# A change to a kernel

A Trainium2 kernel in Tile. Each change is traced through the code before it is run; then its result is given, and at the end why.

## The inputs

From the reference program:

~~~python
D_MODEL = 1024
BATCH = 1
SEQ = 1024
DEPTH = 2
GRID_W = 64
N_HEADS = 16
N_KV_HEADS = 4
HEAD_DIM = D_MODEL // N_HEADS
GROUP = N_HEADS // N_KV_HEADS
Q_BLOCK = 128
ROPE_THETA = 10000.0
ATTN_QKV = N_HEADS * HEAD_DIM + 2 * N_KV_HEADS * HEAD_DIM
GLA_HEADS = 4
GLA_DK = D_MODEL // 2 // GLA_HEADS
GLA_DV = D_MODEL // GLA_HEADS
GLA_QK = GLA_HEADS * GLA_DK
GLA_V = GLA_HEADS * GLA_DV
GATE_RANK = 16
GATE_TAU = 16.0
GLA_CHUNK = 64
GLA_IN = 2 * GLA_QK + 2 * GLA_V + 2 * GATE_RANK
D_FF = 4 * D_MODEL
N_MIXERS = 2
N_ATTN = (DEPTH + 1) // 2
N_GLA = DEPTH // 2
EPS = 1e-6
kernel_name = 'hybrid_gqa_axialrope_bigla_sqrelu'
_drawn_inputs = setup_inputs
def setup_inputs(seed: int = 0) -> dict:
    key = jax.random.key(seed)
    ks = jax.random.split(key, 16)
    nrm = lambda k, shape, fan_in: jax.random.normal(k, shape, jnp.float32) * (fan_in ** -0.5)
    gain = lambda k, shape: 1.0 + 0.05 * jax.random.normal(k, shape, jnp.float32)
    return {
        'x': jax.random.normal(ks[0], (BATCH, SEQ, D_MODEL), jnp.float32),
        'norm_mix': gain(ks[1], (DEPTH, D_MODEL)),
        'norm_mlp': gain(ks[2], (DEPTH, D_MODEL)),
        'attn_w_qkv': nrm(ks[3], (N_ATTN, D_MODEL, ATTN_QKV), D_MODEL),
        'attn_q_norm': gain(ks[4], (N_ATTN, HEAD_DIM)),
        'attn_k_norm': gain(ks[5], (N_ATTN, HEAD_DIM)),
        'attn_w_o': nrm(ks[6], (N_ATTN, N_HEADS * HEAD_DIM, D_MODEL), N_HEADS * HEAD_DIM),
        'gla_w_in': nrm(ks[7], (N_GLA, D_MODEL, GLA_IN), D_MODEL),
        'gla_w_gate_up': nrm(ks[8], (N_GLA, 2, GATE_RANK, GLA_QK), GATE_RANK),
        'gla_b_gate': 0.1 * jax.random.normal(ks[9], (N_GLA, 2, GLA_QK), jnp.float32),
        'gla_out_norm': gain(ks[10], (N_GLA, GLA_DV)),
        'gla_w_o': nrm(ks[11], (N_GLA, GLA_V, D_MODEL), GLA_V),
        'mlp_w_in': nrm(ks[12], (DEPTH, D_MODEL, D_FF), D_MODEL),
        'mlp_w_out': nrm(ks[13], (DEPTH, D_FF, D_MODEL), D_FF),
        'final_norm': gain(ks[14], (D_MODEL,)),
    }
def setup_inputs(seed=0):
    import zlib
    import numpy as np
    out = dict(_drawn_inputs(seed))
    spreads = {}
    factors = {'attn_q_norm': 8.0, 'attn_k_norm': 8.0, 'gla_b_gate': 3.001, 'gla_out_norm': 2.938}
    for name, (base, spread) in spreads.items():
        noise = np.random.default_rng([zlib.crc32(name.encode()), seed]).standard_normal(out[name].shape)
        drawn = base * np.exp(spread * noise) if base else spread * noise
        out[name] = __import__('jax').numpy.asarray(drawn.astype(out[name].dtype))
    for name, factor in factors.items():
        out[name] = (out[name] * factor).astype(out[name].dtype)
    return out
~~~

## The kernel

This version passes the check below.

~~~python
from contextlib import ExitStack
from functools import partial
import concourse.bass as bass
import concourse.tile as tile
from concourse import mybir
from concourse.masks import make_identity
F32 = mybir.dt.float32
F32R = mybir.dt.float32r
AF = mybir.ActivationFunctionType
ALU = mybir.AluOpType
AX = mybir.AxisListType
PSUM = bass.MemoryType.PSUM
DRAM = bass.MemoryType.DRAM
P = 128
D = 1024
S = 1024
KT = D // P
HN = S // 2
HALF = (slice(0, HN), slice(HN, S))
EPS = 1e-6
FF = 4096
NFT = FF // P
FG = 2
NCH = S // P
TW = 132
LEAD = 22
LAG = 3
C_MIX0, C_MLP0, C_MIX1, C_MLP1, C_FIN, C_QA, C_QB, C_KA, C_KB, C_OUT, NCOL = 0, 8, 16, 24, 32, 40, 41, 42, 43, 44, 46
def trunk_kernel(tc, xT, wqk, wv, wo, win0, wout0, gqk, gv, gr, gz, gate, gwo, win1, wout1, cols, rope, cmat, yT):
    nc = tc.nc
    def pool_of(stack, name, bufs=1, side=None):
        return stack.enter_context(tc.tile_pool(name=name, bufs=bufs, side=side, reuse_waits="tile"))
    with ExitStack() as top:
        const = pool_of(top, "const")
        wraw = pool_of(top, "wraw", 2)
        wpool = pool_of(top, "wpool", 3)
        big = pool_of(top, "big", 16)
        tmp = pool_of(top, "tmp")
        psum = top.enter_context(tc.tile_pool(name="psum", bufs=1, space=PSUM))
        dram = top.enter_context(tc.tile_pool(name="dram", bufs=1, space=DRAM))
        nc.scalar.preload_act_table_set("natural_log_exp_and_others")
        colt = const.tile([P, NCOL], F32, name="colt")
        nc.sync.dma_start(out=colt, in_=cols)
        gneg = const.tile([P, NCOL], F32, name="gneg")
        nc.vector.tensor_scalar_mul(gneg, colt, -0.5)
        ident = const.tile([P, P], F32, name="ident")
        make_identity(nc, ident)
        ones_f = const.tile([P, P], F32, name="ones_f")
        nc.vector.memset(ones_f, 1.0)
        ones = const.tile([P, P], F32R, name="ones")
        nc.scalar.copy(out=ones, in_=ones_f)
        epst = const.tile([P, 1], F32, name="epst")
        nc.vector.memset(epst, EPS)
        PS_BUFS = {"a": 4, "b": 2, "c": 2}
        def bank(tag):
            return psum.tile([P, HN], F32, tag=tag, name="ps_" + tag, bufs=PS_BUFS[tag])
        def split(hi, lo, src, leng=None):
            nc.scalar.copy(out=hi, in_=src)
            (leng or nc.vector).tensor_tensor(out=lo, in0=src, in1=hi.bitcast(F32), op=ALU.subtract)
        def load_w(src, pool=None, tag="w"):
            raw = wraw.tile([P, D], F32, tag="raw", name="raw")
            nc.sync.dma_start(out=raw, in_=src)
            pl = pool or wpool
            wh = pl.tile([P, D], F32R, tag=tag + "h", name=tag + "h")
            wl = pl.tile([P, D], F32R, tag=tag + "l", name=tag + "l")
            split(wh, wl, raw)
            return wh, wl
        def mm3(ps, wh, wl, xh, xl, start, stop):
            nc.tensor.matmul(ps, wh, xh, start=start, stop=False)
            nc.tensor.matmul(ps, wh, xl, start=False, stop=False)
            nc.tensor.matmul(ps, wl, xh, start=False, stop=stop)
        def proj(tag, w, x, half):
            ps = bank(tag)
            for k in range(KT):
                ks = slice(k * P, k * P + P)
                mm3(ps, w[0][:, ks], w[1][:, ks], x[0][k][half], x[1][k][half], k == 0, k == KT - 1)
            return ps
        def halves(n):
            return [[None, None] for _ in range(n)]
        def newton(x, eps, out=None):
            r0 = tmp.tile([P, HN], F32, tag="rs_r", name="rs_r")
            nc.scalar.activation(out=r0, in_=x, func=AF.Ln, bias=epst)
            nc.scalar.activation(out=r0, in_=r0, func=AF.Exp, scale=-0.5)
            t = tmp.tile([P, HN], F32, tag="rs_t", name="rs_t")
            nc.vector.tensor_tensor(out=t, in0=r0, in1=r0, op=ALU.mult)
            nc.vector.scalar_tensor_tensor(out=t, in0=x, scalar=eps, in1=t, op0=ALU.add, op1=ALU.mult)
            out = t if out is None else out
            nc.vector.scalar_tensor_tensor(out=out, in0=t, scalar=-3.0, in1=r0, op0=ALU.add, op1=ALU.mult)
            return out
        class SumSquares:
            def __init__(self, eng):
                self.eng, self.acc = eng, None
            def add(self, part):
                sq = tmp.tile([P, HN], F32, tag="sq", name="sq", bufs=2)
                nc.scalar.activation(out=sq, in_=part, func=AF.Square)
                if self.acc is not None:
                    self.eng.tensor_tensor(out=sq, in0=self.acc, in1=sq, op=ALU.add)
                self.acc = sq
            def parts(self):
                ah = tmp.tile([P, HN], F32R, tag="sqh", name="sqh")
                al = tmp.tile([P, HN], F32R, tag="sql", name="sql")
                split(ah, al, self.acc)
                self.acc = ah, al
            def total(self, mat):
                if not isinstance(self.acc, tuple):
                    self.parts()
                ps = bank("c")
                nc.tensor.matmul(ps, mat, self.acc[0], start=True, stop=False)
                nc.tensor.matmul(ps, mat, self.acc[1], start=False, stop=True)
                return ps
            def rms(self, n, out=None):
                x = tmp.tile([P, HN], F32, tag="rs_x", name="rs_x")
                nc.scalar.activation(out=x, in_=self.total(ones), func=AF.Copy, scale=1.0 / n)
                return newton(x, EPS, out)
        def gain_split(h, g, xh, xl, k, half, sums):
            xh[k][half] = big.tile([P, HN], F32R, tag="hi", name="xh")
            xl[k][half] = big.tile([P, HN], F32R, tag="lo", name="xl")
            gk = colt[:, g + k : g + k + 1]
            nc.scalar.activation(out=xh[k][half], in_=h, func=AF.Copy, scale=gk)
            sums.add(h)
            nc.vector.scalar_tensor_tensor(out=xl[k][half], in0=h, scalar=gk, in1=xh[k][half].bitcast(F32), op0=ALU.mult, op1=ALU.subtract)
        def by_token(r, half, rt):
            ps = bank("c")
            for i in range(4):
                nc.tensor.transpose(ps[:, i * P : i * P + P], r[:, i * P : i * P + P], ident)
            nc.scalar.activation(out=rt[:, half * 4 : half * 4 + 4], in_=ps.rearrange("p (a b) -> p a b", b=P)[:, :, 0], func=AF.Copy, scale=-0.5)
        kv_dram = dram.tile([4, P, S], F32, name="kv_dram")
        q_dram = [dram.tile([4, P, S], F32, name=f"q_dram{t}") for t in range(4)]
        with ExitStack() as at:
            right = at.enter_context(ExitStack())
            ph0 = at.enter_context(ExitStack())
            pool = pool_of(ph0, "ph0")
            xh, xl, xr = halves(KT), halves(KT), halves(KT)
            rx = pool.tile([P, 2, HN], F32, name="rx")
            rx2 = pool.tile([P, 2, HN], F32, name="rx2")
            rt = const.tile([P, NCH], F32, name="rt")
            xstack = at.enter_context(ExitStack())
            xpool = pool_of(xstack, "xpool", 16)
            wk = [load_w(wqk[8])]
            for half in range(2):
                for k in range(KT):
                    xr[k][half] = xpool.tile([P, HN], F32, tag="xr", name="xr")
                    nc.sync.dma_start(out=xr[k][half], in_=xT[k][:, HALF[half]])
                if half == 0:
                    wk.append(load_w(wqk[9]))
            for half in range(2):
                sums = SumSquares(nc.vector)
                for k in range(KT):
                    gain_split(xr[k][half], C_MIX0, xh, xl, k, half, sums)
                sums.rms(D, rx[:, half])
                nc.scalar.activation(out=rx2[:, half], in_=rx[:, half], func=AF.Square, scale=0.0625)
                by_token(rx[:, half], half, rt)
            x = (xh, xl)
            xstack.close()
            apool = pool_of(right, "apool", side="right")
            va = apool.tile([P, NCH, 2, 3, 64], F32R, name="va")
            vb = apool.tile([P, NCH, 2, 3, 64], F32R, name="vb")
            kp = pool_of(right, "kp", 2, side="right")
            qps = [pool_of(right, "qp", 1, side="right")]
            sp = pool_of(right, "sp", 2, side="right")
            kst, q1, q2, mx = {}, {}, {}, {}
            def load_k(g):
                a = kp.tile([P, S], F32R, tag="k1", name="k1")
                b = kp.tile([65, S], F32R, tag="k2", name="k2")
                rows = slice(g * 32, g * 32 + 32)
                for i in range(4):
                    nc.sync.dma_start(out=a[i * 32 : i * 32 + 32].bitcast(F32), in_=kv_dram[i, rows])
                for i in range(2):
                    nc.sync.dma_start(out=b[i * 32 : i * 32 + 32].bitcast(F32), in_=kv_dram[i, rows])
                nc.scalar.activation(out=b[64:65], in_=a[64:65].bitcast(F32), func=AF.Copy, scale=0.0, bias=1.0)
                kst[g] = (a, b)
            def load_q(h):
                qp = qps[min(h % 3, 1)]
                a = qp.tile([P, S], F32R, tag="q1", name="q1")
                b = qp.tile([65, S], F32R, tag="q2", name="q2")
                src, rows = q_dram[h // 4], slice((h % 4) * 32, (h % 4) * 32 + 32)
                for i in range(4):
                    nc.sync.dma_start(out=a[i * 32 : i * 32 + 32].bitcast(F32), in_=src[i % 2, rows])
                for i in range(2):
                    nc.sync.dma_start(out=b[i * 32 : i * 32 + 32].bitcast(F32), in_=src[2 + i, rows])
                q1[h], q2[h] = a, b
                mx[h] = sp.tile([P, 16], F32, tag="mx", name="mx")
            def max_step(h, i):
                c, half = i // 2, i % 2
                ps = bank("b")
                nc.tensor.matmul(ps, q1[h][:, c * P : c * P + P], kst[h // 4][0][:, HALF[half]], start=True, stop=True)
                nc.vector.tensor_reduce(out=mx[h][:, half * 8 + c : half * 8 + c + 1], in_=ps, axis=AX.X, op=ALU.max, negate=True)
            def max_end(h):
                m = mx[h]
                nc.vector.tensor_tensor(out=m[:, :8], in0=m[:, :8], in1=m[:, 8:], op=ALU.min)
                pt = bank("b")
                nc.tensor.transpose(pt[:8, :P], m[:, :8], ident)
                row = sp.tile([8, P], F32R, tag="row", name="row")
                nc.scalar.copy(out=row, in_=pt[:8, :P])
                nc.sync.dma_start(out=q2[h][64:65].rearrange("p (a b) -> p a b", a=8).bitcast(F32), in_=row.bitcast(F32))
            tabs = pool.tile([P, 2, S], F32, name="tabs")
            blk = pool.tile([P, P], F32R, name="blk")
            nc.sync.dma_start(out=tabs, in_=rope[:, : 2 * S].rearrange("p (a b) -> p a b", a=2))
            blk_f = pool.tile([P, HN], F32, tag="t2", name="blk_f")[:, :P]
            nc.sync.dma_start(out=blk_f, in_=rope[:, 2 * S :])
            nc.scalar.copy(out=blk, in_=blk_f)
            def qk_tile(t, w=None):
                w = w or [load_w(wqk[2 * t]), load_w(wqk[2 * t + 1])]
                ga, gb = (C_KA, C_KB) if t == 4 else (C_QA, C_QB)
                for half in range(2):
                    pab = [proj("a", w[i], x, half) for i in range(2)]
                    rope_end()
                    sums = SumSquares(nc.vector)
                    for ps in pab:
                        sums.add(ps)
                    ab = []
                    for ps, g, nm in ((pab[0], ga, "qa"), (pab[1], gb, "qb")):
                        u = pool.tile([P, HN], F32, tag=nm, name=nm)
                        nc.scalar.activation(out=u, in_=ps, func=AF.Copy, scale=colt[:, g : g + 1])
                        ab.append(u)
                    sums.parts()
                    rope_late.append(partial(rotate, t, half, sums, *ab))
            rope_late = []
            def rope_end():
                if rope_late:
                    rope_late.pop()()
            def rotate(t, half, sums, a, b):
                sl = HALF[half]
                xq = tmp.tile([P, HN], F32, tag="rs_x", name="rs_x")
                nc.vector.tensor_tensor(out=xq, in0=sums.total(blk), in1=rx2[:, half], op=ALU.mult)
                r = newton(xq, EPS)
                nc.vector.tensor_tensor(out=r, in0=r, in1=rx[:, half], op=ALU.mult)
                cc, ss = tabs[:, 0, sl], tabs[:, 1, sl]
                for i, (u, v, op) in enumerate(((a, b, ALU.subtract), (b, a, ALU.add))):
                    t1 = pool.tile([P, HN], F32, tag="t1", name="t1", bufs=2)
                    t2 = pool.tile([P, HN], F32, tag="t2", name="t2")
                    (nc.gpsimd if i else nc.vector).tensor_tensor(out=t1, in0=u, in1=cc, op=ALU.mult)
                    nc.gpsimd.tensor_tensor(out=t2, in0=v, in1=ss, op=ALU.mult)
                    nc.vector.tensor_tensor(out=t1, in0=t1, in1=t2, op=op)
                    nc.vector.scalar_tensor_tensor(out=t1, in0=t1, scalar=(0.25 if t == 4 else 0.03125), in1=r, op0=ALU.mult, op1=ALU.mult)
                    hi = pool.tile([P, HN], F32R, tag=f"qo{i}", name="qoh")
                    lo = pool.tile([P, HN], F32R, tag=f"qo{2 + i}", name="qol")
                    split(hi, lo, t1)
                    dst = kv_dram if t == 4 else q_dram[t]
                    nc.sync.dma_start(out=dst[i, :, sl], in_=hi.bitcast(F32))
                    nc.sync.dma_start(out=dst[2 + i, :, sl], in_=lo.bitcast(F32))
            def v_tiles():
                wvv = [load_w(wv[i]) for i in range(2)]
                for c in range(NCH):
                    if c == 2:
                        rope_end()
                        ph0.close()
                    ps = bank("a")
                    half, cs = c // 4, slice((c % 4) * P, (c % 4) * P + P)
                    for k in range(KT):
                        ns = slice((k % 4) * 256, (k % 4) * 256 + 256)
                        mm3(ps[:, :256], xh[k][half][:, cs], xl[k][half][:, cs], wvv[k // 4][0][:, ns], wvv[k // 4][1][:, ns], k == 0, k == KT - 1)
                    pv = ps[:, :256].rearrange("p (a b d) -> p a b d", a=2, b=2)
                    for i in range(2):
                        nc.scalar.activation(out=va[:, c, i, ::2], in_=pv[:, i], func=AF.Copy, scale=rt[:, c : c + 1])
                        nc.vector.scalar_tensor_tensor(out=vb[:, c, i, ::2], in0=pv[:, i], scalar=rt[:, c : c + 1], in1=va[:, c, i, ::2].bitcast(F32), op0=ALU.mult, op1=ALU.subtract)
            qk_tile(4, wk)
            qk_tile(0)
            fill = ones_f[:, None, :64].to_broadcast([P, NCH * 2, 64])
            nc.gpsimd.tensor_copy(out=va[:, :, :, 1].rearrange("p c a d -> p (c a) d"), in_=fill)
            nc.gpsimd.tensor_scalar_mul(vb[:, :, :, 1].rearrange("p c a d -> p (c a) d"), fill, 0.0)
            qk_tile(1)
            qk_tile(2)
            qk_tile(3)
            load_k(0)
            load_q(0)
            for i in range(16):
                max_step(0, i)
            max_end(0)
            v_tiles()
            oh, ol = halves(KT), halves(KT)
            pp = pool_of(at, "pp", 4)
            qps.append(pool_of(at, "qp2", 2))
            queue = []
            def scores(h, half, c):
                g, cs, sl = h // 4, slice(c * P, c * P + P), HALF[half]
                ps = bank("a")
                nc.tensor.matmul(ps, kst[g][0][:, cs], q1[h][:, sl], start=True, stop=False)
                nc.tensor.matmul(ps, kst[g][1][:, cs], q2[h][:, sl], start=False, stop=True)
                p = pp.tile([P, HN], F32, tag="p", name="p", bufs=3)
                phh = pp.tile([P, HN], F32R, tag="ph", name="ph")
                pll = pp.tile([P, HN], F32R, tag="pl", name="pl")
                nc.scalar.activation(out=phh, in_=ps, func=AF.Exp)
                nc.scalar.activation(out=p, in_=ps, func=AF.Exp)
                (nc.vector if c % 2 == 0 else nc.gpsimd).tensor_tensor(out=pll, in0=p, in1=phh.bitcast(F32), op=ALU.subtract)
                queue.append((h, half, c, phh, pll))
            def values():
                h, half, c, phh, pll = queue.pop(0)
                g = h // 4
                if c == 0:
                    out_bank[0] = bank("c")
                po = out_bank[0]
                two = slice(g % 2, g % 2 + 2)
                mm3(po, va[:, c, g // 2, two].rearrange("p a d -> p (a d)"), vb[:, c, g // 2, two].rearrange("p a d -> p (a d)"),
                    phh, pll, c == 0, c == NCH - 1)
                if c < NCH - 1:
                    return
                if h % 2 == 0:
                    oh[h // 2][half] = big.tile([P, HN], F32R, tag="hi", name="oh")
                    ol[h // 2][half] = big.tile([P, HN], F32R, tag="lo", name="ol")
                dst_h, dst_l = oh[h // 2][half], ol[h // 2][half]
                r0 = tmp.tile([P, HN], F32, tag="rs_r", name="r0")
                tt = tmp.tile([P, HN], F32, tag="rs_t", name="tt")
                top_, bot = slice(0, 64), slice(64, P)
                orow, srow = (bot, top_) if g % 2 else (top_, bot)
                nc.scalar.activation(out=r0[srow], in_=po[srow], func=AF.Ln)
                nc.scalar.activation(out=r0[srow], in_=r0[srow], func=AF.Exp, scale=-1.0)
                nc.vector.tensor_tensor(out=tt[srow], in0=po[srow], in1=r0[srow], op=ALU.mult)
                nc.vector.scalar_tensor_tensor(out=tt[orow], in0=tt[srow], scalar=-2.0, in1=r0[srow], op0=ALU.add, op1=ALU.mult)
                nc.vector.scalar_tensor_tensor(out=r0[orow], in0=po[orow], scalar=-1.0, in1=tt[orow], op0=ALU.mult, op1=ALU.mult)
                rows = bot if h % 2 else top_
                nc.scalar.copy(out=dst_h[rows], in_=r0[orow])
                src = r0
                if rows != orow:
                    nc.scalar.copy(out=tt[rows], in_=r0[orow])
                    src = tt
                nc.vector.tensor_tensor(out=dst_l[rows], in0=src[rows], in1=dst_h[rows].bitcast(F32), op=ALU.subtract)
            out_bank = [None]
            unit = 16
            for step in range(256):
                h = step // 16
                scores(h, step // 8 % 2, step % 8)
                while unit < min(256, step + LEAD):
                    n, i = unit // 16, unit % 16
                    if i == 0:
                        if n % 4 == 0:
                            load_k(n // 4)
                        load_q(n)
                    max_step(n, i)
                    if i == 15:
                        max_end(n)
                    unit += 1
                if len(queue) > LAG:
                    values()
            while queue:
                values()
            right.close()
        h_dram = dram.tile([KT, P, S], F32, name="h_dram")
        def layer_rest(w, src, o, gcol, win, wout, last):
            with ExitStack() as ph:
                nn = pool_of(ph, "nn")
                hp = pool_of(ph, "hp")
                pool = pool_of(ph, "mlpp", 3)
                ht = halves(KT)
                x = halves(KT), halves(KT)
                rm = [None, None]
                def mid_norm(half, sums):
                    rm[half] = sums.rms(D, wpool.tile([P, HN], F32, tag="ro", name="rm", bufs=2))
                late = None
                for half in range(2):
                    sums = SumSquares(nc.vector if half else nc.gpsimd)
                    for m in range(KT):
                        if late and m == 4:
                            mid_norm(*late)
                        wm = load_w(w[m])
                        xr = nn.tile([P, HN], F32, tag="xn", name="xr", bufs=2)
                        nc.sync.dma_start(out=xr, in_=src[m][:, HALF[half]])
                        ps = proj("a", wm, o, half)
                        h = ht[m][half] = hp.tile([P, HN], F32, name=f"h{m}_{half}")
                        nc.vector.tensor_tensor(out=h, in0=ps, in1=xr, op=ALU.add)
                        gain_split(h, gcol, *x, m, half, sums)
                    late = half, sums
                w1, hid = {}, {}
                def hidden(f, half):
                    if half == 0:
                        w1[f] = load_w(win[f])
                        hid[f] = [pool.tile([P, S], F32R, tag=t, name=t) for t in ("hh", "hl")]
                    sl = HALF[half]
                    ps = proj("a", w1[f], x, half)
                    r = nn.tile([P, HN], F32, tag="xn", name="r", bufs=2)
                    nc.vector.scalar_tensor_tensor(out=r, in0=ps, scalar=0.0, in1=rm[half], op0=ALU.max, op1=ALU.mult)
                    sq = nn.tile([P, HN], F32, tag="r2", name="r2", bufs=2)
                    nc.scalar.activation(out=sq, in_=r, func=AF.Square, scale=0.5)
                    split(hid[f][0][:, sl], hid[f][1][:, sl], sq)
                todo = [(0, 0), (1, 0), (2, 0), (0, 1), (1, 1), (2, 1)] + [(f, half) for f in range(3, NFT) for half in range(2)]
                for f0 in range(0, NFT, FG):
                    while todo and todo[0][0] < f0 + FG or (f0 + FG - 1, 1) in todo:
                        if late and todo[0] == (0, 1):
                            mid_norm(*late)
                            late = None
                        hidden(*todo.pop(0))
                    ws = [load_w(wout[f], pool, "v") for f in range(f0, f0 + FG)]
                    final = f0 + FG == NFT
                    if final:
                        xo, ro = (halves(KT), halves(KT)), [None, None]
                    for half in range(2):
                        sl = HALF[half]
                        sums = SumSquares(nc.vector if last else nc.gpsimd)
                        for m in range(KT):
                            if final and half and m == 5 and not last:
                                norm_of(0, late)
                            ms = slice(m * P, m * P + P)
                            ps = bank("a" if final and m % 3 < 2 else "b")
                            for i in range(FG):
                                mm3(ps, ws[i][0][:, ms], ws[i][1][:, ms], hid[f0 + i][0][:, sl], hid[f0 + i][1][:, sl], i == 0, i == FG - 1)
                            h = ht[m][half]
                            nc.vector.tensor_tensor(out=h, in0=ps, in1=h, op=ALU.add)
                            if final and last:
                                sums.add(h)
                            elif final:
                                gain_split(h, C_MIX1, *xo, m, half, sums)
                                nc.sync.dma_start(out=h_dram[m][:, sl], in_=h)
                        early, late = late, sums
                        def norm_of(half, sums):
                            ro[half] = sums.rms(D, wpool.tile([P, HN], F32, tag="ro", name="ro", bufs=2))
                if last:
                    norm_of(0, early)
                    norm_of(1, late)
                    for half in range(2):
                        for k in range(KT):
                            h = ht[k][half]
                            nc.scalar.activation(out=h, in_=h, func=AF.Copy, scale=gneg[:, C_FIN + k : C_FIN + k + 1])
                            (nc.gpsimd if k % 3 == 2 else nc.vector).tensor_tensor(out=h, in0=h, in1=ro[half], op=ALU.mult)
                            nc.sync.dma_start(out=yT[k][:, HALF[half]], in_=h)
                return xo, ro, partial(norm_of, 1, late)
        x, rg, norm_end = layer_rest(wo, xT, (oh, ol), C_MLP0, win0, wout0, False)
        og_dram = dram.tile([2, KT, P, S], F32, name="og_dram")
        with ExitStack() as ph:
            xh, xl = x
            g1 = pool_of(ph, "g1")
            gc = pool_of(ph, "gc")
            g2 = pool_of(ph, "g2", 2)
            cm = gc.tile([P, 2 * TW + 2 * P], F32, name="cm")
            nc.sync.dma_start(out=cm, in_=cmat)
            tmat = cm[:, : 2 * TW].rearrange("p (d n) -> p d n", d=2)
            mask = cm[:, 2 * TW : 2 * TW + P].bitcast(mybir.dt.uint32)
            diag = cm[:, 2 * TW + P :]
            zt = gc.tile([33, S], F32, name="zt")
            rt = gc.tile([P, NCH], F32, name="rt")
            nc.vector.memset(zt[32:33], 1.0)
            def log_sigmoid(ps, out=None):
                e = g2.tile([P, HN], F32, tag="ls_e", name="ls_e")
                nc.scalar.activation(out=e, in_=ps, func=AF.Abs)
                nc.scalar.activation(out=e, in_=e, func=AF.Exp, scale=-1.0)
                nc.scalar.activation(out=e, in_=e, func=AF.Ln, bias=1.0)
                o = e if out is None else out
                nc.vector.scalar_tensor_tensor(out=o, in0=ps, scalar=0.0, in1=e, op0=ALU.min, op1=ALU.subtract)
                return o
            def in_proj(hd, wz=None, late=None):
                gt = g2.tile([33, 256], F32, tag="gt", name="gt", bufs=1)
                nc.sync.dma_start(out=gt, in_=gate[:, hd])
                kt = g2.tile([P, S], F32, tag="kt", name="kt")
                qt = g2.tile([P, S], F32, tag="qt", name="qt", bufs=1)
                wk = load_w(gqk[2 * hd + 1])
                wq = load_w(gqk[2 * hd]) if wz else None
                def feat(t, w, half, scale, n=P):
                    nc.vector.scalar_tensor_tensor(
                        out=t[:n, HALF[half]], in0=proj("b", w, x, half)[:n], scalar=-0.5 * scale, in1=rg[half][:n],
                        op0=ALU.mult, op1=ALU.mult)
                for half in range(2):
                    if wz:
                        if half:
                            norm_end()
                        feat(zt, wz, half, 1.0, 32)
                        feat(qt, wq, half, P ** -0.5)
                    feat(kt, wk, half, 1.0)
                    if half == 0 and late:
                        late()
                if wz:
                    for half in range(2):
                        by_token(rg[half], half, rt)
                lg = g1.tile([P, NCH, 256], F32, tag="lg", name="lg")
                def logits(c):
                    ps = bank("b")
                    for i in range(2):
                        nc.tensor.matmul(ps[:, i * 256 : i * 256 + 256], zt[:, (c + i) * P : (c + i + 1) * P], gt, start=True, stop=True)
                    log_sigmoid(ps, lg[:, c : c + 2].rearrange("p a b -> p (a b)"))
                wvv = [load_w(gv[2 * hd + i]) for i in range(2)]
                v = g2.tile([P, NCH, 256], F32, tag="v", name="v")
                for c in range(NCH - 1, -1, -1):
                    half, cs = c // 4, slice((c % 4) * P, (c % 4) * P + P)
                    if c % 2:
                        logits(c - 1)
                    ps = bank("b")
                    for k in range(KT):
                        ns = slice((k % 4) * 256, (k % 4) * 256 + 256)
                        mm3(ps[:, :256], xh[k][half][:, cs], xl[k][half][:, cs], wvv[k // 4][0][:, ns], wvv[k // 4][1][:, ns], k == 0, k == KT - 1)
                    nc.scalar.activation(out=v[:, c], in_=ps[:, :256], func=AF.Copy, scale=rt[:, c : c + 1])
                if not wz:
                    wq = load_w(gqk[2 * hd])
                    for half in range(2):
                        feat(qt, wq, half, P ** -0.5)
                return qt, kt, lg, v
            def silu_r(hd):
                sr = []
                for e in range(2):
                    w = load_w(gr[2 * hd + e])
                    t = g1.tile([P, S], F32, tag=f"sr{e}", name=f"sr{e}")
                    for half in range(2):
                        ps = proj("b", w, x, half)
                        y = t[:, HALF[half]]
                        nc.vector.scalar_tensor_tensor(out=y, in0=ps, scalar=-0.5, in1=rg[half], op0=ALU.mult, op1=ALU.mult)
                        ls = log_sigmoid(y)
                        nc.scalar.activation(out=ls, in_=ls, func=AF.Exp)
                        nc.vector.tensor_tensor(out=y, in0=y, in1=ls, op=ALU.mult)
                    sr.append(t)
                return sr
            def sweep_back(qt, kt, lg, v):
                qe = g1.tile([P, NCH, 2, P], F32, tag="qe", name="qe")
                am = g1.tile([P, NCH, P], F32, tag="am", name="am")
                sb_ = g1.tile([P, NCH, 256], F32, tag="sb", name="sb")
                kf = g1.tile([P, NCH, P], F32, tag="kf", name="kf")
                ex = g1.tile([P, NCH, 2, 4], F32, tag="ex", name="ex")
                st = None
                for c in range(NCH - 1, -1, -1):
                    cs = slice(c * P, c * P + P)
                    pb = bank("a")
                    for d in range(2):
                        nc.tensor.matmul(pb[:, d * TW : d * TW + TW], lg[:, c, d * P : d * P + P], tmat[:, d], start=True, stop=True)
                    b = pb[:, : 2 * TW].rearrange("p (d n) -> p d n", d=2)
                    nc.scalar.activation(out=ex[:, c], in_=b[:, :, P:], func=AF.Exp)
                    e1 = g2.tile([P, 2, P], F32, tag="e1", name="e1")
                    e2 = g2.tile([P, 2, P], F32, tag="e2", name="e2")
                    nc.scalar.activation(out=e2, in_=b[:, :, :P], func=AF.Exp, scale=-1.0)
                    nc.scalar.activation(out=e1, in_=b[:, :, :P], func=AF.Exp)
                    ke = g2.tile([P, 2, P], F32, tag="ke", name="ke")
                    nc.vector.tensor_tensor(out=ke, in0=e2, in1=kt[:, None, cs].to_broadcast([P, 2, P]), op=ALU.mult)
                    nc.vector.tensor_tensor(out=qe[:, c], in0=e1, in1=qt[:, None, cs].to_broadcast([P, 2, P]), op=ALU.mult)
                    pa = bank("a")
                    for d in range(2):
                        nc.tensor.transpose(pa[:, 256 + d * P : 384 + d * P], ke[:, d], ident)
                    for d in range(2):
                        nc.tensor.matmul(pa[:, d * P : d * P + P], ke[:, d], qe[:, c, d], start=True, stop=True)
                    kn = g2.tile([P, P], F32, tag="kn", name="kn")
                    nc.scalar.copy(out=kn, in_=pa[:, 384:])
                    if c < NCH - 1:
                        nc.scalar.copy(out=kf[:, c], in_=pa[:, 256:384])
                    nc.scalar.copy(out=am[:, c], in_=pa[:, :P])
                    nc.vector.copy_predicated(am[:, c], mask, pa[:, P : 2 * P])
                    nc.gpsimd.tensor_tensor(out=am[:, c], in0=am[:, c], in1=diag, op=ALU.mult)
                    if c < NCH - 1:
                        nc.vector.tensor_scalar(out=sb_[:, c], in0=st, scalar1=ex[:, c, 1, 0:1], scalar2=None, op0=ALU.mult)
                    if c > 0:
                        pk = bank("a")
                        nc.tensor.matmul(pk[:, :256], kn, v[:, c], start=True, stop=True)
                        n = g2.tile([P, 256], F32, tag="st", name="st")
                        nc.scalar.activation(out=n, in_=pk[:, :256], func=AF.Copy, scale=ex[:, c, 1, 1:2])
                        if st is not None:
                            nc.vector.scalar_tensor_tensor(out=n, in0=st, scalar=ex[:, c, 1, 2:3], in1=n, op0=ALU.mult, op1=ALU.add)
                        st = n
                return qe, am, sb_, kf, ex
            def gate_out(hd, half, sr, po):
                sl = HALF[half]
                sums = SumSquares(nc.vector)
                for e in range(2):
                    sums.add(po[e])
                r = sums.rms(256)
                for e in range(2):
                    y = tmp.tile([P, HN], F32, tag="sq", name="y", bufs=2)
                    nc.vector.scalar_tensor_tensor(out=y, in0=po[e], scalar=gneg[:, C_OUT + e : C_OUT + e + 1], in1=r, op0=ALU.mult, op1=ALU.mult)
                    nc.vector.tensor_tensor(out=y, in0=y, in1=sr[e][:, sl], op=ALU.mult)
                    if hd == 3:
                        k = 2 * hd + e
                        gh[k][half] = big.tile([P, HN], F32R, tag="hi", name="og")
                        gl[k][half] = big.tile([P, HN], F32R, tag="lo", name="og")
                        split(gh[k][half], gl[k][half], y)
                        continue
                    yh = tmp.tile([P, HN], F32R, tag="sqh", name="yh")
                    yl = tmp.tile([P, HN], F32R, tag="sql", name="yl")
                    split(yh, yl, y)
                    nc.sync.dma_start(out=og_dram[0, 2 * hd + e, :, sl], in_=yh.bitcast(F32))
                    nc.sync.dma_start(out=og_dram[1, 2 * hd + e, :, sl], in_=yl.bitcast(F32))
            def sweep_out(hd, v, sr, qe, am, sb_, kf, ex):
                st, late = None, None
                for half in range(2):
                    po = [bank("a") for _ in range(2)]
                    for ci in range(4):
                        if late and ci == 2:
                            late()
                        c = half * 4 + ci
                        if c < NCH - 1:
                            pk = bank("c")
                            nc.tensor.matmul(pk[:, :256], kf[:, c], v[:, c], start=True, stop=True)
                        if st is not None:
                            sf = g2.tile([P, 256], F32, tag="sf", name="sf", bufs=1)
                            nc.vector.tensor_scalar(out=sf, in0=st, scalar1=ex[:, c, 0, 0:1], scalar2=None, op0=ALU.mult)
                        for e in range(2):
                            es = slice(e * P, e * P + P)
                            o = po[e][:, ci * P : ci * P + P]
                            nc.tensor.matmul(o, v[:, c, es], am[:, c], start=True, stop=False)
                            if c < NCH - 1:
                                nc.tensor.matmul(o, sb_[:, c, es], qe[:, c, 1], start=False, stop=st is None)
                            if st is not None:
                                nc.tensor.matmul(o, sf[:, es], qe[:, c, 0], start=False, stop=True)
                        if c < NCH - 1:
                            n = g2.tile([P, 256], F32, tag="stf", name="stf")
                            nc.scalar.activation(out=n, in_=pk[:, :256], func=AF.Copy, scale=ex[:, c, 0, 1:2])
                            if st is not None:
                                nc.vector.scalar_tensor_tensor(out=n, in0=st, scalar=ex[:, c, 0, 2:3], in1=n, op0=ALU.mult, op1=ALU.add)
                            st = n
                    late = partial(gate_out, hd, half, sr, po)
                return late
            cur = in_proj(0, load_w(gz))
            late = None
            gh, gl = halves(KT), halves(KT)
            for hd in range(4):
                qt, kt, lg, v = cur
                core = sweep_back(qt, kt, lg, v)
                sr = silu_r(hd)
                if hd == 3:
                    for half in range(2):
                        for k in range(6):
                            for i, dst, tag in ((0, gh, "hi"), (1, gl, "lo")):
                                dst[k][half] = big.tile([P, HN], F32R, tag=tag, name="og")
                                nc.sync.dma_start(out=dst[k][half].bitcast(F32), in_=og_dram[i, k, :, HALF[half]])
                late = sweep_out(hd, v, sr, *core)
                if hd + 1 < 4:
                    cur = in_proj(hd + 1, late=late)
                else:
                    late()
        layer_rest(gwo, h_dram, (gh, gl), C_MLP1, win1, wout1, True)
def _layout(inp):
    import numpy as np
    f = lambda a: np.ascontiguousarray(np.asarray(a, dtype=np.float32))
    g = lambda n: np.asarray(inp[n])
    def tiles(w):
        m = w.shape[1] // P
        return f(w.reshape(KT, P, m, P).transpose(2, 1, 0, 3).reshape(m, P, D))
    def moving(w):
        return f(w.reshape(2, 4, P, 256).transpose(0, 2, 1, 3).reshape(2, P, D))
    out = {"xT": f(g("x")[0].T.reshape(KT, P, S))}
    w = g("attn_w_qkv")[0]
    a, i = np.meshgrid(np.arange(2), np.arange(16), indexing="ij")
    dim = (a * 32 + i).reshape(-1)
    cq = []
    for t in range(4):
        for part in (0, 16):
            cq.append(np.concatenate([(4 * t + j) * 64 + dim + part for j in range(4)]))
    for part in (0, 16):
        cq.append(np.concatenate([1024 + j * 64 + dim + part for j in range(4)]))
    out["wqk"] = tiles(w[:, np.concatenate(cq)])
    out["wv"] = moving(w[:, 1280:])
    out["wo"] = tiles(g("attn_w_o")[0])
    out["win0"] = tiles(g("mlp_w_in")[0])
    out["wout0"] = f(g("mlp_w_out")[0].reshape(NFT, P, D))
    gi = g("gla_w_in")[0]
    out["gqk"] = tiles(gi[:, np.concatenate([np.arange(P) + o + hd * P for hd in range(4) for o in (0, 512)])])
    out["gv"] = f(np.concatenate([moving(gi[:, 1024 + hd * 256 : 1280 + hd * 256]) for hd in range(4)]))
    out["gr"] = tiles(gi[:, 2048:3072])
    z = np.zeros((D, P), np.float32)
    z[:, :32] = gi[:, 3072:]
    out["gz"] = tiles(z)[0]
    gu, bg = g("gla_w_gate_up")[0], g("gla_b_gate")[0]
    gate = np.zeros((33, 4, 2, P), np.float32)
    for d in range(2):
        gate[d * 16 : d * 16 + 16, :, d] = gu[d].reshape(16, 4, P)
        gate[32, :, d] = bg[d].reshape(4, P)
    out["gate"] = f(gate.reshape(33, 4, 256))
    out["gwo"] = tiles(g("gla_w_o")[0])
    out["win1"] = tiles(g("mlp_w_in")[1])
    out["wout1"] = f(g("mlp_w_out")[1].reshape(NFT, P, D))
    cols = np.zeros((P, NCOL), np.float32)
    for c, v in ((C_MIX0, g("norm_mix")[0]), (C_MLP0, g("norm_mlp")[0]), (C_MIX1, g("norm_mix")[1]),
                 (C_MLP1, g("norm_mlp")[1]), (C_FIN, g("final_norm")), (C_OUT, g("gla_out_norm")[0])):
        cols[:, c : c + len(v) // P] = v.reshape(-1, P).T
    for c, v in ((C_QA, g("attn_q_norm")[0]), (C_KA, g("attn_k_norm")[0])):
        cols[:, c] = np.tile(v[dim], 4)
        cols[:, c + 1] = np.tile(v[dim + 16], 4)
    out["cols"] = cols
    inv = (10000.0 ** (-np.arange(0, 32, 2, dtype=np.float64) / 32)).astype(np.float32)
    t = np.arange(S)
    ang = np.stack([inv[:, None] * (t // 64).astype(np.float32), inv[:, None] * (t % 64).astype(np.float32)])
    ang = np.tile(ang.reshape(32, S), (4, 1)).astype(np.float64)
    blk = np.kron(np.eye(4), np.ones((32, 32)))
    out["rope"] = f(np.concatenate([np.cos(ang), np.sin(ang), blk], 1))
    j, t = np.meshgrid(np.arange(P), np.arange(P), indexing="ij")
    jj = np.arange(P)[:, None]
    full = np.ones((P, 1))
    cf = np.concatenate([(j <= t) * 1.0 - (j <= 63), jj <= 63, jj > 63, full, full], 1) / 16
    cb = np.concatenate([(j >= t) * 1.0 - (j >= 64), jj >= 64, jj < 64, full, full], 1) / 16
    mask = (j > t).astype(np.uint32).view(np.float32)
    out["cmat"] = np.ascontiguousarray(np.concatenate([f(cf), f(cb), mask, f(1.0 + np.eye(P))], 1))
    return out
_OUT = (KT, P, S)
def kernel(**inputs):
    import numpy as _np
    import concourse.bacc as _bacc
    import concourse.tile as _tile
    from concourse import mybir as _mybir
    from concourse.bass_utils import run_bass_kernel_spmd as _run
    nc = _bacc.Bacc("TRN2", target_bir_lowering=False, num_devices=1)
    arrays, args = {}, []
    for name, a in _layout(inputs).items():
        arrays[f"in_{name}_dram"] = a
        args.append(nc.dram_tensor(f"in_{name}_dram", a.shape, _mybir.dt.from_np(a.dtype), kind="ExternalInput").ap())
    args.append(nc.dram_tensor("out_dram", _OUT, F32, kind="ExternalOutput").ap())
    with _tile.TileContext(nc) as tc:
        trunk_kernel(tc, *args)
    r = _run(nc, [arrays], core_ids=[0])
    return _np.ascontiguousarray(r.results[0]["out_dram"].reshape(D, S).T).reshape(1, S, D)
~~~

## The check

Each version is built for the chip and then run in the instruction-level simulator with its race detector on. The run must end, and the outputs must be finite and agree with the reference within bounds. A version can fail by a data race, a semaphore race, a deadlock, NaN or inf, wrong values, a read of memory that it has not written, or a refusal by the build. The simulator fills memory that was never written with NaN and refuses most reads of bytes that still belong to an earlier tile. Tile gives a tile its slot at its first write; tiles of one tag take their slots in the order in which the code first writes them, while other ready work may be reordered; a deadlock over slots is found when the kernel is built. The race detector takes semaphore waits and drains, with what follows from them, as order. Queue order serves between TensorE's matmuls and transposes, except in the row-tile case below; on another engine it does not order a compute instruction's write after an earlier compute instruction's read, whatever the distance. It also counts as data races, when nothing orders them, two engines on one PSUM bank and 32-partition quadrant, reads included; two matmuls from different row tiles of one tiling mode into one bank and quadrant; and two Pool instructions in which different Q7 cores both read or both write the same 16 partitions, the cores being counted from each operand's start partition. A wait on an engine's compute instruction covers its earlier compute instructions. Most reads of SBUF or PSUM bytes last written under another tensor's name are refused, padding included.

## Change 1, to the kernel above

~~~diff
--- before.py
+++ after.py
@@ -112,12 +112,13 @@
                 x = tmp.tile([P, HN], F32, tag="rs_x", name="rs_x")
                 nc.scalar.activation(out=x, in_=self.total(ones), func=AF.Copy, scale=1.0 / n)
                 return newton(x, EPS, out)
-        def gain_split(h, g, xh, xl, k, half, sums):
+        def gain_split(h, g, xh, xl, k, half, sums=None):
             xh[k][half] = big.tile([P, HN], F32R, tag="hi", name="xh")
             xl[k][half] = big.tile([P, HN], F32R, tag="lo", name="xl")
             gk = colt[:, g + k : g + k + 1]
             nc.scalar.activation(out=xh[k][half], in_=h, func=AF.Copy, scale=gk)
-            sums.add(h)
+            if sums:
+                sums.add(h)
             nc.vector.scalar_tensor_tensor(out=xl[k][half], in0=h, scalar=gk, in1=xh[k][half].bitcast(F32), op0=ALU.mult, op1=ALU.subtract)
         def by_token(r, half, rt):
             ps = bank("c")
@@ -144,14 +145,21 @@
                 if half == 0:
                     wk.append(load_w(wqk[9]))
             for half in range(2):
-                sums = SumSquares(nc.vector)
                 for k in range(KT):
-                    gain_split(xr[k][half], C_MIX0, xh, xl, k, half, sums)
-                sums.rms(D, rx[:, half])
+                    gain_split(xr[k][half], C_MIX0, xh, xl, k, half)
+            x = (xh, xl)
+            xsums = [SumSquares(nc.gpsimd) for _ in range(2)]
+            def x_squares(half):
+                for k in range(KT):
+                    xsums[half].add(xr[k][half])
+            def x_norm(half):
+                xsums[half].rms(D, rx[:, half])
                 nc.scalar.activation(out=rx2[:, half], in_=rx[:, half], func=AF.Square, scale=0.0625)
-                by_token(rx[:, half], half, rt)
-            x = (xh, xl)
+            x_squares(0)
+            x_squares(1)
             xstack.close()
+            hooks = [lambda: None, partial(x_norm, 0), partial(x_norm, 1)]
+            hooks += [partial(by_token, rx[:, half], half, rt) for half in range(2)]
             apool = pool_of(right, "apool", side="right")
             va = apool.tile([P, NCH, 2, 3, 64], F32R, name="va")
             vb = apool.tile([P, NCH, 2, 3, 64], F32R, name="vb")
@@ -204,6 +212,8 @@
                 ga, gb = (C_KA, C_KB) if t == 4 else (C_QA, C_QB)
                 for half in range(2):
                     pab = [proj("a", w[i], x, half) for i in range(2)]
+                    if hooks:
+                        hooks.pop(0)()
                     rope_end()
                     sums = SumSquares(nc.vector)
                     for ps in pab:
@@ -242,9 +252,12 @@
             def v_tiles():
                 wvv = [load_w(wv[i]) for i in range(2)]
                 for c in range(NCH):
-                    if c == 2:
+                    if c == 1:
                         rope_end()
                         ph0.close()
+                    for i in range(3 * c - 6, 3 * c - 3):
+                        if 0 <= i < 16:
+                            max_step(0, i)
                     ps = bank("a")
                     half, cs = c // 4, slice((c % 4) * P, (c % 4) * P + P)
                     for k in range(KT):
@@ -264,9 +277,6 @@
             qk_tile(3)
             load_k(0)
             load_q(0)
-            for i in range(16):
-                max_step(0, i)
-            max_end(0)
             v_tiles()
             oh, ol = halves(KT), halves(KT)
             pp = pool_of(at, "pp", 4)
~~~

### Trace

1. The hunks, in order.
- `gain_split`: `sums` becomes optional, so `sums.add(h)` is skipped for the layer-0 calls. Touches tag `sq` in `tmp`.
- Input norm: squares move to `x_squares` with two `SumSquares(nc.gpsimd)`. `rms`, `rx2` and `by_token` move into a list `hooks` of five entries. Touches tags `sq`, `sqh`, `sql`, `rs_x`, `rs_r`, `rs_t`, PSUM tag `c`, tiles `rx`, `rx2`, `rt`.
- `qk_tile`: one hook runs per half, after both `proj` calls and before `rope_end()`.
- `v_tiles`: `rope_end()` and `ph0.close()` move from c=2 to c=1. `max_step(0, i)` is spread over c. Touches PSUM tag `b`, `mx[0]`.
- Main body: the sixteen `max_step(0, i)` and `max_end(0)` are removed. Touches `q2[0][64:65]`.

2. `gain_split`. The calls in `layer_rest` still pass a `SumSquares` object. The class defines neither `__len__` nor `__bool__`, so `if sums:` is true there. In layer 0, `xh` and `xl` are written as before.

3. Operands of the new adds. `self.eng.tensor_tensor(out=sq, in0=self.acc, in1=sq, op=ALU.add)` now runs on GpSimd. Both inputs are [128, 512] fp32 SBUF tiles starting at partition 0, and `part` is read by ScalarE only. No PSUM operand reaches GpSimd, and each core stays on its own 16 partitions. Legal.

4. Tag `sq` in `x_squares`. The line is `sq = tmp.tile([P, HN], F32, tag="sq", name="sq", bufs=2)`: two slots. Number the tiles in write order.
- `x_squares(0)`: s0 (k=0) takes slot A. s1 takes slot B, and its add reads s0, which frees A. s2 takes A, and so on. s7 (k=7) sits in B and is `xsums[0].acc`. Its add frees s6 in A.
- The only later reader of s7 is `split(ah, al, self.acc)` in `parts()`, reached through `rms` and `total` from `x_norm(0)`, which is hook number 1.
- `x_squares(1)`: s8 (k=0) takes A. `xsums[1].acc` is None, so there is no add, and s8 stays live until the add of s9.
- s9 (k=1) needs a slot. A holds s8 and B holds s7.

5. Can either slot be freed for s9? s8 is read only by the add into s9, which needs s9 written first, so A cannot free. B frees when `split` in `x_norm(0)` has read s7: `nc.scalar.copy(out=hi, in_=src)` and the subtract, which write `ah` (tag `sqh`) and `al` (tag `sql`). Other ready work may be reordered, so the question is whether this `split` can be moved ahead of s9.

6. Order of first writes on `sqh`. The line is `ah = tmp.tile([P, HN], F32R, tag="sqh", name="sqh")`, in pool `tmp` with one buffer. The hooks run as follows.
- `qk_tile(4)`, half 0: hook 0 is `lambda: None`. `rope_end()` finds an empty list. `sums.add(ps)` twice writes s16 and s17 (s8 to s15 belong to half 1). `sums.parts()` writes the first `sqh` tile, H0, from s17.
- `qk_tile(4)`, half 1: hook 1, `x_norm(0)`, writes the second `sqh` tile, H1, from s7.

Tiles of one tag are first written in code order, so H1 comes after H0. H0 reads s17, and s17 comes after s9 in the order of tag `sq`.

7. The cycle.
- s9 waits for a slot of `sq`, which needs s7 released.
- s7 is released after the write of H1 reads it.
- H1 follows H0 on tag `sqh`.
- H0 needs s17.
- s17 follows s9 on tag `sq`.

Every link is a printed line. No reordering opens it, because two links are same-tag order and the others are data or slot dependencies. In the passing version `sums.rms(D, rx[:, half])` came directly after the eight adds, so the accumulator was consumed before the next half began. The change removes that property.

8. A second cycle on `sqh`, independent of the count of `sq` slots. H1 needs the single `sqh` slot, held by H0. H0 is read by `sums.total(blk)` in `rotate(4, 0)`, written after hook 1. Those matmuls take a bank of tag `c` with 2 slots: `x_norm(0)` writes the first `c` tile by a matmul that reads H1, and `rotate` writes the second. Code order on tag `c` puts the matmul on H0 after the matmul on H1. H1 therefore waits for the release of H0, which waits for a matmul that follows one needing H1. This is also a deadlock over slots.

9. Writers before readers for the moved names. `rotate(4, 0)` reads `rx[:, 0]` and `rx2[:, 0]` after hook 1 wrote them. `rotate(4, 1)` runs in `qk_tile(0)` half 0, after hook 2 `x_norm(1)`. Hooks 3 and 4 run in `qk_tile(0)` half 1 and `qk_tile(1)` half 0 and fill `rt[:, 0:4]` and `rt[:, 4:8]`, before `v_tiles` reads `rt`. `xstack.close()` follows the last read of `xr` in `x_squares(1)`. These orders hold.

10. `max_step` indices. `range(3*c-6, 3*c-3)` gives -6..-4 at c=0 and -3..-1 at c=1, both filtered out. It gives 0..2 at c=2, 6..8 at c=4, 12..14 at c=6, and 15..17 at c=7, of which 15 passes. All sixteen columns of `mx[0]` are written once. Tag `b` has 2 banks and each tile is read by its own `tensor_reduce`, so slots recycle. `load_q(0)` reads `q_dram[0]`, complete since `qk_tile(1)` half 0. `rope_end()` at c=1 runs `rotate(3, 1)` before `ph0.close()`, so its tiles are still in an open pool.

11. The removed `max_end(0)`. Its last line, `nc.sync.dma_start(out=q2[h][64:65]...)`, is the only writer of row 64 of `q2[h]`, since `load_q` fills `b[0:32]` and `b[32:64]` only. The main loop starts at `unit = 16`, so `max_end(n)` is called for n=1..15. No call for head 0 remains. `scores(0, 0, 0)` issues `nc.tensor.matmul(ps, kst[g][1][:, cs], q2[h][:, sl], ...)` over 65 partitions, and row 64 of `q2[0]` is unwritten. In a run this would be a read of memory never written under that name, certain on every schedule.

12. Weighing. Three faults stand: the cycle over `sq` and `sqh` (steps 4 to 7), the cycle over `sqh` and PSUM `c` (step 8), and the unwritten row 64 of `q2[0]` (step 11). A deadlock over slots is found when the kernel is built, whereas the unwritten read is met only in the simulator, after the build. Both cycles follow from the slot counts and the same-tag write order, so neither depends on timing. The forecast is that the build stops on a slot deadlock at the tenth `sq` tile, before the missing row is ever read.

Verdict before the run: it deadlocks (chance of passing: 1 in 100).

### Result

The version deadlocked.

~~~text
DeadlockException: Deadlock detected!
Tile sq_238 (needed by I-239, InstActivation from kernel.py::95) is waiting for a slot of tag 'sq' (without tag= or offset=, a tile's tag is its name) of pool 'tmp' (bufs=2); all of that tag's slots are held by sq_233, sq_236.
Tile ps_a_472 (needed by I-473, InstMatmult from kernel.py::69) is waiting for a slot of tag 'a' of pool 'psum' (bufs=4); all of that tag's slots are held by ps_a_280, ps_a_305, ps_a_343, ps_a_368.
Tile wh_705 (needed by I-707, InstTensorCopy from kernel.py::58) is waiting for a slot of tag 'wh' (without tag= or offset=, a tile's tag is its name) of pool 'wpool' (bufs=3); all of that tag's slots are held by wh_462, wh_468, wh_699.
Tile raw_921 (needed by I-922, InstDMACopy from kernel.py::62) is waiting for a slot of tag 'raw' (without tag= or offset=, a tile's tag is its name) of pool 'wraw' (bufs=2); all of that tag's slots are held by raw_703, raw_915.
If the tiles on a line above must be live at the same time, raise bufs= for their tag or give some of them another tag.
  line 697, in kernel: with _tile.TileContext(nc) as tc:
~~~

## Trying a fix

Steps 4 to 7 found it: waiting sq_238 is s9, and its holders sq_233 and sq_236 are s7 and s8. The waits for ps_a_472, wh_705 and raw_921 likely follow from it. Steps 8 and 11 name two further faults for the repair: held `sqh` and the missing `max_end(0)`.

~~~diff
--- before.py
+++ after.py
@@ -153,4 +153,6 @@
                 for k in range(KT):
                     xsums[half].add(xr[k][half])
+                nc.gpsimd.tensor_copy(out=rx[:, half], in_=xsums[half].acc)
+                xsums[half].acc = rx[:, half]
             def x_norm(half):
                 xsums[half].rms(D, rx[:, half])
@@ -159,5 +161,5 @@
             x_squares(1)
             xstack.close()
-            hooks = [lambda: None, partial(x_norm, 0), partial(x_norm, 1)]
+            hooks = [partial(x_norm, 0), partial(x_norm, 1)]
             hooks += [partial(by_token, rx[:, half], half, rt) for half in range(2)]
             apool = pool_of(right, "apool", side="right")
@@ -213,7 +215,7 @@
                 for half in range(2):
                     pab = [proj("a", w[i], x, half) for i in range(2)]
+                    rope_end()
                     if hooks:
                         hooks.pop(0)()
-                    rope_end()
                     sums = SumSquares(nc.vector)
                     for ps in pab:
@@ -279,4 +281,5 @@
             load_q(0)
             v_tiles()
+            max_end(0)
             oh, ol = halves(KT), halves(KT)
             pp = pool_of(at, "pp", 4)
~~~

Copying each finished sum into `rx[:, half]` frees its `sq` slot without a new tile. Running `rope_end()` before the hook releases `sqh` before `x_norm(1)` takes it, and `x_norm(0)` still precedes `rotate(4, 0)`. `max_end(0)` after `v_tiles()` fills row 64 once all sixteen maxima exist. No pool grows. The remaining risk is that `rx` now holds first a sum and then its norm, or a fault hidden by the early stop. Chance of passing: 88 in 100.

The patched version passed the check.

The run confirms that the patched version builds and passes; it was not run on a chip. The patch cures the fault: the copy into `rx[:, half]` ends the hold on `sq`, and `rope_end()` before the hook frees `sqh`. It gives up the empty first hook, so both norms and both `by_token` calls come one half earlier than the change set them, and adds two Pool copies. No hunk was tested alone.

## Why change 1 failed

The rule comes from the check's statement on Tile: tiles of one tag are first written in code order. The release of a value kept in a rotating tag must therefore not need a later tile of that tag that finds no slot while the value is held. The running sum itself may need the next tile, as long as a slot is free for it. The slot count, `bufs=2`, stands in the code.

Before the change, `sums.rms(D, rx[:, half])` directly after the eight adds consumed the accumulator, and no `sqh` tile of `qk_tile` was live across that norm.

The second rule is for the single `sqh` slot, which step 8 found and no message names. The split sums of a deferred `rotate` hold it, so they must be read before a norm asks for it. The third is that row 64 of `q2[0]` needs its only writer, `max_end(0)`, before the first scores.

The message places the exception at the `TileContext` line.

On a chip. The build stops while the instructions are being ordered, so no program exists and nothing reaches a chip.

The trace in hindsight. The forecast was right. Steps 4 to 7 decided it, and they hold: two `sq` slots, both held, with the release of s7 tied to the write order of `sqh`. None rested on left-out lines.

The result fits the ranking in step 12. The second cycle of step 8 is not named in the message and was not run alone; the patched version lacks it, because `rope_end()` lets `rotate` read the held `sqh` tile before `x_norm(1)` writes the next. The unwritten row 64 of `q2[0]` in step 11 was not reached; the patched version lacks it too, through `max_end(0)` after `v_tiles()`.

To carry over. When a change defers the consumer of an accumulator held in a rotating tag, count the tiles of that tag live at the next first write against `bufs`. Then check whether the deferred consumer writes a tag whose earlier tile itself needs a later tile of the blocked tag.
